# A change to a kernel

A Trainium2 kernel in raw Bass. Each change is traced through the code before it is run; then its result is given, and at the end why.

## The inputs

From the reference program:

~~~python
D_MODEL = 1024
BATCH = 1
SEQ = 512
DEPTH = 1
HEAD_DIM = 64
MIX_WIDTH = D_MODEL
RWKV_WIDTH = MIX_WIDTH // 2
FOX_WIDTH = MIX_WIDTH - RWKV_WIDTH
RWKV_HEADS = RWKV_WIDTH // HEAD_DIM
FOX_HEADS = FOX_WIDTH // HEAD_DIM
DECAY_LORA = 64
AAA_LORA = 64
GATE_LORA = 128
RWKV_IN = 3 * RWKV_WIDTH + DECAY_LORA + AAA_LORA + GATE_LORA
FOX_IN = 3 * FOX_WIDTH + FOX_HEADS
IN_WIDTH = RWKV_IN + FOX_IN
RWKV_SPLITS = [RWKV_WIDTH, 2 * RWKV_WIDTH, 3 * RWKV_WIDTH,
               3 * RWKV_WIDTH + DECAY_LORA, 3 * RWKV_WIDTH + DECAY_LORA + AAA_LORA]
FOX_SPLITS = [FOX_WIDTH, 2 * FOX_WIDTH, 3 * FOX_WIDTH]
Q_BLOCK = 128
N_EXPERTS = 32
TOP_K = 4
D_FF = D_MODEL
MOE_BLOCK = 128
SWIGLU_ALPHA = 1.702
SWIGLU_LIMIT = 7.0
RMS_EPS = 1e-5
RWKV_GN_EPS = 64e-5
kernel_name = "hymba_rwkv7_fox_moe_layer"
_drawn_inputs = setup_inputs
def setup_inputs(seed: int = 0) -> dict:
    key = jax.random.key(seed)
    ks = jax.random.split(key, 25)
    L = DEPTH
    f32 = jnp.float32
    def nrm(k, shape, scale):
        return scale * jax.random.normal(k, shape, f32)
    return {
        "x": jax.random.normal(ks[0], (BATCH, SEQ, D_MODEL), f32),
        "attn_norm_g": 1.0 + nrm(ks[1], (L, D_MODEL), 0.02),
        "w_in": nrm(ks[2], (L, D_MODEL, IN_WIDTH), D_MODEL ** -0.5),
        "rwkv_mu": jax.random.uniform(ks[3], (L, RWKV_IN), f32),
        "rwkv_w0": jax.random.uniform(ks[4], (L, RWKV_WIDTH), f32, -6.0, -0.5),
        "rwkv_w_up": nrm(ks[5], (L, DECAY_LORA, RWKV_WIDTH), 0.5 * DECAY_LORA ** -0.5),
        "rwkv_a0": nrm(ks[6], (L, RWKV_WIDTH), 0.5),
        "rwkv_a_up": nrm(ks[7], (L, AAA_LORA, RWKV_WIDTH), AAA_LORA ** -0.5),
        "rwkv_g_up": nrm(ks[8], (L, GATE_LORA, RWKV_WIDTH), GATE_LORA ** -0.5),
        "rwkv_k_k": 0.85 + nrm(ks[9], (L, RWKV_WIDTH), 0.02),
        "rwkv_k_a": 1.0 + nrm(ks[10], (L, RWKV_WIDTH), 0.02),
        "rwkv_r_k": nrm(ks[11], (L, RWKV_HEADS, HEAD_DIM), 0.1),
        "rwkv_ln_w": 1.0 + nrm(ks[12], (L, RWKV_WIDTH), 0.02),
        "rwkv_ln_b": nrm(ks[13], (L, RWKV_WIDTH), 0.01),
        "fox_f_bias": jax.random.uniform(ks[14], (L, FOX_HEADS), f32, 1.0, 4.0),
        "fox_out_g": 1.0 + nrm(ks[15], (L, FOX_WIDTH), 0.02),
        "w_out": nrm(ks[16], (L, MIX_WIDTH, D_MODEL), MIX_WIDTH ** -0.5),
        "ffn_norm_g": 1.0 + nrm(ks[17], (L, D_MODEL), 0.02),
        "router_w": nrm(ks[18], (L, D_MODEL, N_EXPERTS), D_MODEL ** -0.5),
        "router_b": nrm(ks[19], (L, N_EXPERTS), 0.01),
        "expert_w1": nrm(ks[20], (L, N_EXPERTS, D_MODEL, 2 * D_FF), D_MODEL ** -0.5),
        "expert_b1": nrm(ks[21], (L, N_EXPERTS, 2 * D_FF), 0.01),
        "expert_w2": nrm(ks[22], (L, N_EXPERTS, D_FF, D_MODEL), D_FF ** -0.5),
        "expert_b2": nrm(ks[23], (L, N_EXPERTS, D_MODEL), 0.01),
        "final_norm_g": 1.0 + nrm(ks[24], (D_MODEL,), 0.02),
    }
def setup_inputs(seed=0):
    import zlib
    import numpy as np
    out = dict(_drawn_inputs(seed))
    spreads = {}
    factors = {'rwkv_w_up': 2.772,
     'rwkv_k_k': 3.683,
     'rwkv_ln_w': 3.328,
     'rwkv_ln_b': 6.506,
     'expert_b1': 8.0,
     'expert_b2': 8.0,
     'final_norm_g': 2.852}
    for name, (base, spread) in spreads.items():
        noise = np.random.default_rng([zlib.crc32(name.encode()), seed]).standard_normal(out[name].shape)
        drawn = base * np.exp(spread * noise) if base else spread * noise
        out[name] = __import__('jax').numpy.asarray(drawn.astype(out[name].dtype))
    for name, factor in factors.items():
        out[name] = (out[name] * factor).astype(out[name].dtype)
    return out
~~~

## The kernel

This version passes the check below. Parts that the changes do not touch are left out, as marked.

~~~python
import concourse.bass as bass
from concourse import mybir
from contextlib import ExitStack
import math
def hymba_layer(nc, x, attn_norm_g, w_in, mu, w0, w_up, a0, a_up, g_up, k_k, k_a, r_k, ln_w, ln_b,
                f_bias, out_g, w_out, ffn_norm_g, router_w, router_b, w1, b1, w2, b2, final_norm_g, out):
    f32 = mybir.dt.float32
    f32r = mybir.dt.float32r
    bf16 = mybir.dt.bfloat16
    i32 = mybir.dt.int32
    u32 = mybir.dt.uint32
    ALU = mybir.AluOpType
    ACT = mybir.ActivationFunctionType
    AX = mybir.AxisListType.X
    P = 128
    T, D = x.shape[1], x.shape[2]
    TT, KT = T // P, D // P
    H, N = r_k.shape[1], r_k.shape[2]
    HW = H * N
    JT = HW // P
# ... lines 21 to 28 left out
    NS = 96
# ... lines 30 to 37 left out
    UNITS = W1U + W2U
# ... lines 39 to 47 left out
    DB = 1 << LOW
    ND = C // DB
    RMS_EPS, GN_EPS = 1e-5, 64e-5
    SPARE = P
# ... lines 52 to 54 left out
    h2_rows = nc.dram_tensor("h2_rows", [T + SPARE, D], f32).ap()
    x_sum = nc.dram_tensor("x_sum", [T + SPARE, D], f32).ap()
    ctx = ExitStack()
    with ctx:
        end_of = {}
        def sb(name, shape, dt=f32):
            tensor = ctx.enter_context(nc.sbuf_tensor(name, shape, dt))
            end_of[name] = nc.sbuf_base
            return tensor
        def rounded(name, owner, owner_words, first_word, shape):
            return nc.alloc_sbuf_tensor_at(name, shape, f32r, offset=end_of[owner] - 4 * (owner_words - first_word))
        def sem(name):
            return ctx.enter_context(nc.semaphore(name))
# ... lines 68 to 74 left out
        def region(t2d, off, size):
            return t2d[:, off:off + size]
# ... lines 77 to 119 left out
        KAR = per_chunk(*(region(m, 0, H * 2 * C).rearrange("p (h t) -> p h t", h=H) for m in (qkf, CTf)))
        BR = per_chunk(*(region(m, o, H * C).rearrange("p (h t) -> p h t", h=H) for m, o in ((qkf, 2 * H * C), (Lf, 0))))
        MV = per_chunk(region(qkf, 3 * H * C + HW, HW), region(Lf, H * C + HW, HW))
# ... lines 123 to 126 left out
        U = per_chunk(region(fv2, TT * HW + 2 * HW, HW), region(XTf, HW, HW))
        sbf = shiftbuf[:, :, :].rearrange("p b t -> p (b t)")
# ... lines 129 to 143 left out
        xg = region(ARf, 0, 2 * D).rearrange("p (b d) -> p b d", b=2)
# ... lines 145 to 161 left out
        onehot = region(BKf, 0, TT * TOPK * E).rearrange("p (t k e) -> p t k e", t=TT, e=E)
        slotk = region(BKf, CW, TT * TOPK * E).rearrange("p (t k e) -> p t k e", t=TT, e=E)
# ... lines 164 to 170 stand in the diff
        biasrows = region(ARf, 0, 2 * CW)
        VR = {}
# ... lines 173 to 216 left out
        fst = sb("fst", [P, H])
# ... lines 218 to 220 left out
        gst = sb("gst", [P, 3, H])
        iotaE = sb("iotaE", [P, E])
        iotaO = sb("iotaO", [P, NOVF])
        lane = sb("lane", [P, 2])
        iotaS = sb("iotaS", [P, NS])
# ... lines 226 to 230 left out
        tokid = sb("tokid", [P, TT], i32)
# ... lines 232 to 235 left out
        Msel = sb("Msel", [P, TT, E], bf16)
# ... lines 237 to 241 left out
        pos = sb("pos", [P, TT, E])
        fox_rms_of = pos[:, 0, :].rearrange("p (t h) -> p t h", t=TT)
# ... lines 244 to 247 left out
        ovf_row = sb("ovf_row", [NS, E])
        ovf_at = sb("ovf_at", [NS, E], i32)
# ... lines 250 to 255 stand in the diff
        gates_of = tok_gate[:, :, :, :].bitcast(f32)[:, :, :, 1]
        all_gates = sb("all_gates", [P, TT, 3, E])
# ... lines 258 to 263 left out
        idx = sb("idx", [NS, 2], i32)
        idy = sb("idy", [NS, 2], i32)
        banks = ctx.enter_context(nc.psum_tensor("banks", [P, 8, 512], f32))
        bank = [banks[:, b, :] for b in range(8)]
        turned = banks[:, 0:2, 0:4 * NS].rearrange("p b (k s) -> p b k s", s=NS)
# ... lines 269 to 274 stand in the diff
        x_in = [sem(f"x_in{t}") for t in range(TT)]
        vec_in = sem("vec_in")
# ... lines 277 to 284 left out
        dve_step = sem("dve_step")
# ... lines 286 to 334 left out
        h2_stored = [sem(f"h2_stored{t}") for t in range(TT)]
        idx_copied = sem("idx_copied")
# ... lines 337 to 349 left out
        ovf_full = sem("ovf_full")
# ... lines 351 to 357 stand in the diff
        waited = sem("waited")
        xg_loaded = [sem(f"xg_loaded{q}") for q in range(2)]
# ... lines 360 to 366 left out
        xt_full = sem("xt_full")
# ... lines 368 to 374 stand in the diff
        sig_ready = sem("sig_ready")
# ... lines 376 to 380 left out
        store_done = [sem(f"store_done{q}") for q in range(2)]
# ... lines 382 to 391 left out
        for tt in range(TT):
# ... lines 393 to 435 left out
        def prepare(tt):
            tokens = [("vt", tt), ("bt", tt), ("kt", tt)]
            masked = [("KAR", tt, g, jj) for jj in range(2) for g in range(2)] + [("BR", tt, g) for g in range(2)]
            return [("kt", tt)] if tt == 0 else tokens + masked
        def between(a, b):
            st, taken = [], 0
            for n, stage in enumerate(a):
                st.append(stage)
                while taken * len(a) < (n + 1) * len(b) and taken < len(b):
                    st.append(b[taken])
                    taken += 1
                if stage[0] == "fox":
                    st.append(("foxT", stage[1]))
            return st
        fox_stages = [("fox", i) for i in range(FOX_STEPS)]
        rwkv_stages = [("KAR", 0, g, 0) for g in range(2)] + [("fvT", JT - 1), ("fox", 0)] + [("KAR", 0, g, 1) for g in range(2)] + [("foxT", 0)] \
            + [("fox", 1)] + [("BR", 0, g) for g in range(2)] + [("foxT", 1)] + [("fox", 2)] + [("vt", 0), ("bt", 0)] + [("foxT", 2)] \
            + [("fox", 3), ("foxT", 3)]
        rwkv_stages += between(fox_stages[FOX_ALONE:], by_halves((0, 1)))
        recurrence = between(inversion((2, 3)),
# ... lines 456 to 468 stand in the diff
                        ("pos", 2), ("o", 3, 1), ("x0", 0), ("h2T", 3, 1), ("lg", 3), ("x0", 1),
                        ("pos", 3), ("x0", 2), ("x0", 3)]
        def turned_in(tt):
            t = tt % (TT - 1)
            return slice(t * P, (t + 1) * P)
        def inside(tt, half):
            return {(2, 0): 0, (3, 0): 1, (3, 1): 2}.get((tt, half))
        nth_of = {0: 0, 1: 0, "r": 0, "p": 0}
        for st in rwkv_stages:
# ... lines 478 to 504 left out
        def filled(eng, *name):
            b, n = plan[name]
            eng.wait_ge(bank_full[b], n + 1)
        def emptied(eng, *name):
            b, n = plan[name]
            eng.wait_ge(bank_free[b], n + 1)
        def free_of(name):
            return bank_free[plan[name][0]]
        def wait_lo(eng, i, n):
            eng.wait_ge(lo_ready, i * (2 * UNITS) + (n + 1 + RAW))
        def wait_used(eng, i, n):
            eng.wait_ge(unit_used, i * (2 * UNITS) + (n + 1 + HI))
# ... lines 517 to 529 left out
        def _(sp):
# ... lines 531 to 541 left out
            at = 0
            for src in (attn_norm_g, mu, w0, a0, k_k, k_a, None, out_g, ffn_norm_g):
                v = r_k[0].rearrange("h n -> (h n)") if src is None else src[0]
                n = v.shape[0] // P
                sp.dma_start(vec_rows[at:at + n, :], v.rearrange("(j p) -> j p", p=P)).then_inc(vec_in, 16)
# ... lines 547 to 558 left out
            def write_blocks(j):
                sp.wait_ge(scm_ready, j + 1)
                for k in range(ND):
                    at = slice(k * DB, (k + 1) * DB)
                    sp.dma_start(diag_in[j, k].rearrange("m r c -> r m c"), L_all[at, j, :, at]).then_inc(diag_written[j // 2], 16)
# ... lines 564 to 567 left out
            def write_inverses(f):
# ... lines 569 to 574 left out
                for k in range(ND):
                    at = slice(k * DB, (k + 1) * DB)
# ... lines 577 to 606 left out
            for r in range(FIRST):
                sp.sem_inc(raw_loaded[r], 16)
            for k in range(RAW - 2):
                load_w1(sp, 0, k, FIRST + k)
            for tt in range(TT):
# ... lines 612 to 618 left out
                sp.dma_start(h2_rows[tt * P:(tt + 1) * P, :], h2row[:, tt, :]).then_inc(h2_stored[tt], 16)
            for tt in range(TT):
                sp.wait_ge(h2_stored[tt], 16)
            sp.wait_ge(xt_full, 2)
# ... lines 623 to 655 left out
            for q in range(2):
                sp.wait_ge(store_done[q], npairs * 16 + 16)
# ... lines 658 to 665 left out
        def _(pool):
            steps = [0]
            def step(ins):
                steps[0] += 1
                ins.then_inc(pool_step, 1)
                pool.wait_ge(pool_step, steps[0])
# ... lines 672 to 678 left out
            pool.sem_inc(consts_ready, 1)
# ... lines 680 to 683 left out
            pool.sem_inc(consts_ready, 1)
# ... lines 685 to 716 left out
            pool.sem_inc(consts_ready, 1)
            step(nc.gpsimd.iota(iotaEi[:, :], pattern=[[1, E]], base=0, channel_multiplier=0))
            step(nc.gpsimd.iota(iotaOi[:, :], pattern=[[1, NOVF]], base=0, channel_multiplier=0))
            step(nc.gpsimd.iota(tokid[:, :], pattern=[[P, TT]], base=0, channel_multiplier=1))
            step(nc.gpsimd.iota(iotaSi[:, :], pattern=[[1, NS]], base=1, channel_multiplier=0))
            step(nc.gpsimd.tensor_copy(iotaS[:, :], iotaSi[:, :]))
            step(nc.gpsimd.tensor_copy(ones_b[:, :], stepm[:, OFF + P:OFF + 2 * P]))
            step(nc.gpsimd.tensor_copy(ahead_b[:, :], stepm[:, OFF - 1:OFF - 1 + P]))
            step(nc.gpsimd.tensor_copy(iotaE[:, :], iotaEi[:, :]))
# ... lines 726 to 731 stand in the diff
            step(nc.gpsimd.iota(zero_i[:, :, 0], pattern=[[0, E]], base=T, channel_multiplier=1))
            step(nc.gpsimd.tensor_copy(tok_gate[:, :, :, 0], tokid[:, :].unsqueeze(2).to_broadcast([P, TT, TOPK])))
            pool.sem_inc(consts_ready, 1)
# ... lines 735 to 737 left out
            for q, rows in enumerate((h2_rows, x_sum)):
                pool.dma_start(rows[T:T + SPARE, :], zrow).then_inc(store_done[q], 16)
# ... lines 740 to 744 left out
            def substitute(f, s):
# ... lines 746 to 750 left out
                if s == 1:
                    pool.sem_inc(diag_inverted[f], 1)
# ... lines 753 to 776 left out
            for st in rwkv_stages:
# ... lines 778 to 794 left out
                if kind == "yT" and tt >= 2:
                    scale_y(tt)
                if st in (("KAR", 1, 0, 0), ("KAR", 2, 0, 0)):
                    scale_y(tt - 1)
            filled(pool, "Y", TT - 1)
# ... lines 800 to 805 stand in the diff
                        slot_tokens, bass.IndirectOffsetOnAxis(ap=sloti[:, tt, k:k + 1], axis=0),
                        tok_gate[:, tt, k, :], None).then_inc(tokens_stored, 16)
            pool.wait_ge(tokens_stored, 16 * TT * TOPK)
# ... lines 809 to 820 stand in the diff
                pool.indirect_dma_start(xg[0:NS, q, :], None, h2_rows,
                                        bass.IndirectOffsetOnAxis(ap=idx[:, q:q + 1], axis=0))\
                    .then_inc(xg_loaded[q], 16)
            def add_rows(i, q, b, first=False):
                if first and q == 0:
                    pool.wait_ge(b2_in, 16 * TT)
                    pool.wait_ge(store_done[0], 16)
                nc.gpsimd.tensor_copy(idy[:, q:q + 1], idx_all[:, bass.ds(b, 1), 0]).then_inc(idy_copied, 1)
                pool.wait_ge(idy_copied, b + 2)
                pool.wait_ge(y_scaled, b + 2)
                pool.wait_ge(store_done[1 - q], i * 16 + 16 * q)
                pool.sem_inc(waited, 1)
# ... lines 833 to 841 stand in the diff
                pool.wait_ge(sums_started[tt], 16)
                pool.wait_ge(b2_taken, tt + 1)
                pool.dma_start(x_sum[tt * P:(tt + 1) * P, :], b2_rows[tt], accum_op=ALU.add).then_inc(b2_in, 16)
            add_rows(1, 0, 0, True)
            gather(4, 0)
            add_rows(1, 1, 1)
            def overflow_tokens(j, q, counted):
                nc.gpsimd.tensor_copy(ovf_col[:, q:q + 1], ovf_at[:, bass.ds(j, 1)]).then_inc(ovf_offset, 1)
                pool.wait_ge(ovf_offset, counted)
                pool.sem_inc(waited, 1)
                pool.indirect_dma_start(ovf_pair[:, q, :], None, slot_tokens,
                                        bass.IndirectOffsetOnAxis(ap=ovf_col[:, q:q + 1], axis=0)).then_inc(ovf_in, 16)
                pool.wait_ge(ovf_in, counted * 16)
                nc.gpsimd.tensor_copy(idx_all[:, bass.ds(j + E, 1), :], ovf_pair[:, q:q + 1, :]).then_inc(ovf_placed, 1)
                pool.wait_ge(ovf_placed, counted)
                pool.sem_inc(waited, 1)
# ... lines 858 to 876 left out
        def fox_out_T(act, qb):
# ... lines 878 to 880 left out
            ins.then_inc(free_of(("foT", qb)), 1)
        @block.scalar
        def _(act):
            steps = [0]
            def step(ins):
                steps[0] += 1
                ins.then_inc(act_step, 1)
                act.wait_ge(act_step, steps[0])
# ... lines 889 to 918 left out
            def v_transposed(j):
                filled(act, "fvT", j)
                if j == 0:
                    for q in range(2):
                        act.wait_ge(store_done[q], 16)
                    act.wait_ge(zeros_stored, 16 * (EXTRA + 1))
                nc.scalar.copy(foxv[:, :, j * P:(j + 1) * P], bank[plan[("fvT", j)][0]][:, :].rearrange("p (t c) -> p t c", t=TT))\
                    .then_inc(free_of(("fvT", j)), 1)
            def bonus_out(j):
                filled(act, "bonus", j)
                nc.scalar.copy(bonus[:, :, 2 * j:2 * j + 2], bank[plan[("bonus", j)][0]][:, 0:2 * TT].rearrange("p (t g) -> p t g", g=2))\
                    .then_inc(free_of(("bonus", j)), 1)
            act.wait_ge(vec_ready, 1)
            nth = 0
            for i, m in enumerate(U_ORDER):
# ... lines 934 to 937 left out
                if m < 14:
                    if nth >= 2:
                        act.wait_ge(mixed, nth - 1)
                    nc.scalar.copy(shiftbuf[:, nth % 2, 1:T + 1], src).then_inc(free_of(("u", m)), 1)
                    nth += 1
                elif m < 18:
                    nc.scalar.mul(fqk[:, 0, m - 14, :], src, float(N) ** -0.5).then_inc(free_of(("u", m)), 1)
                elif m < 22:
                    nc.scalar.copy(fqk[:, 1, m - 18, :], src).then_inc(free_of(("u", m)), 1)
                else:
# ... lines 948 to 951 left out
                    nc.scalar.copy(shiftbuf[:, m % 2, 1:T + 1], src).then_inc(free_of(("u", m)), 1)
                if m == 13:
# ... lines 954 to 956 left out
                    act.sem_inc(lora_ready, 1)
# ... lines 958 to 963 left out
                if m == 3:
                    act.wait_ge(consts_ready, 3)
                    for j in range(JT):
                        for nm, dst, bias in (("z", decay_s, "w0"), ("a", aT, "a0")):
                            filled(act, nm, j)
                            nc.scalar.activation(dst[:, j, :], bank[plan[(nm, j)][0]][:, :], ACT.Sigmoid,
                                                 bias=vec(bias, j)).then_inc(free_of((nm, j)), 1)
                if m == 11:
                    for tt in range(TT):
                        filled(act, "g", tt)
                        nc.scalar.copy(G[:, tt, :], bank[plan[("g", tt)][0]][:, :]).then_inc(free_of(("g", tt)), 1)
# ... lines 975 to 996 left out
            def exponentials(i):
# ... lines 998 to 1002 left out
                nc.scalar.activation(fP[:, i % 2, 0:keys], bank[i % 2][:, 0:keys], ACT.Exp, bias=nmx[:, i:i + 1],
                                     accum_out=rsum[:, i:i + 1]).then_inc(free_of(("S", qb, h)), 1)
# ... lines 1005 to 1010 left out
            def move(name, dst, src):
                filled(act, *name)
                nc.scalar.copy(dst, src).then_inc(free_of(name), 1)
# ... lines 1014 to 1024 left out
            for st in rwkv_stages:
# ... lines 1026 to 1054 left out
                elif kind == "o":
                    if st == ("o", TT - 1, 1):
                        filled(act, "o", TT - 1, 0)
                        act.sem_inc(hi_ready, FIRST)
# ... lines 1059 to 1093 left out
                elif kind == "MV":
                    move(st, MV[tt], ps)
                elif kind == "Y" and tt >= 2:
                    y_deviation(tt)
                elif kind == "yT":
                    if tt == 0:
                        act.wait_ge(ct_ready, 2 * NC * (LEVELS - LOW))
                    move(st, hT[:, 0:JT, tt * P:(tt + 1) * P], ps.rearrange("p (j t) -> p j t", j=JT))
            def x_high(b):
# ... lines 1103 to 1109 stand in the diff
            def act_high(b, dst=a_hi):
                act.wait_ge(at_full, b + 1)
                nc.scalar.copy(slots_of(dst), turned).then_inc(a_hi_ready, 1)
            def scale_rows(q, b, stores, i, n_after, src=y_banks):
                act.wait_ge(store_done[q], stores * 16)
                wait_used(act, i, n_after)
                nc.scalar.mul(ob[0:NS, q, :].rearrange("p (h f) -> p h f", h=2), src,
                              slot_gates[:, bass.ds(b, 1)]).then_inc(y_scaled, 1)
# ... lines 1118 to 1121 left out
            def block_work(i, q, last=False):
# ... lines 1123 to 1134 left out
                if not last:
                    x_high(b + 1)
            x_high_first()
            for k in range(2, W1U):
# ... lines 1139 to 1148 stand in the diff
                if tt < TT - 1:
                    act.wait_ge(sums_started[tt + 1], 16)
# ... lines 1151 to 1201 left out
        def _(pe):
            def begin(*name):
                b, n = plan[name]
                if n > 0:
                    pe.wait_ge(bank_free[b], n)
                return bank[b]
            def end(ins, *name):
                ins.then_inc(bank_full[plan[name][0]], 1)
            pe.sem_inc(unit_used, HI + FIRST)
# ... lines 1211 to 1287 left out
            def scores_of_two(i):
# ... lines 1289 to 1297 left out
                for g in range(2):
                    nc.tensor.matmul(ps[g][:, qb * P:keys], identb[:, :], causal[:, :], start=False, stop=False,
                                     skip_group_check=True)
                    end(nc.tensor.matmul(ps[g][:, 0:keys], selh[:, 2 * j + g, :], c3[:, 0:keys], start=False, stop=True,
                                         skip_group_check=True), "S", qb, 2 * j + g)
# ... lines 1303 to 1338 left out
            def token_tile_T(st, src):
                ps = begin(*st)
                for j in range(JT):
                    ins = nc.tensor.transpose(ps[:, j * P:(j + 1) * P], src(j), ident[:, :])
                end(ins, *st)
            def positions(tt):
                ps = begin("pos", tt)
                pe.wait_ge(sel_ready, tt + 1)
                for t2 in range(tt):
                    nc.tensor.matmul(ps[:, 0:E], ones_b[:, :], Msel[:, t2, :], start=(t2 == 0), stop=False, skip_group_check=True)
                ins = nc.tensor.matmul(ps[:, 0:E], ahead_b[:, :], Msel[:, tt, :], start=(tt == 0), stop=True, skip_group_check=True)
                if tt == TT - 1:
                    for t2 in range(TT):
# ... lines 1352 to 1357 stand in the diff
                        pe.wait_ge(bank_free[b], uses[b])
                    pe.sem_inc(xt_full, 1)
                if tt < TT - 1:
# ... lines 1361 to 1373 stand in the diff
                for n in range(4):
                    for b in blocks:
# ... lines 1376 to 1378 left out
            for st in rwkv_stages:
# ... lines 1380 to 1494 left out
                elif kind == "Y":
                    emptied(pe, "U", tt)
                    pe.wait_ge(scores_masked, 6 * tt + 6)
                    for h in range(H):
                        hv = slice(h * N, (h + 1) * N)
                        ins = nc.tensor.matmul(bank[7][:, hv], BR[tt][:, h, :], U[tt][:, hv], start=False, stop=True,
                                               skip_group_check=True)
# ... lines 1502 to 1508 left out
                elif kind == "o":
                    if st == ("o", 0, 0):
                        for qb in range(TT):
                            emptied(pe, "foT", qb)
                    if tt == 0:
                        pe.wait_ge(w_out_loaded[st[2]], 16)
                    emptied(pe, "yT", tt)
                    ps = begin(*st)
# ... lines 1517 to 1521 left out
                    end(ins, *st)
                elif kind == "pos":
                    if tt == TT - 1:
                        positions(tt)
                elif kind == "x0":
                    first_tokens(tt)
                elif kind == "h2T":
                    emptied(pe, "o", tt, st[2])
                    ps = begin(*st)
# ... lines 1531 to 1533 left out
                    end(ins, *st)
                elif kind == "lg":
                    pe.wait_ge(rw_ready, 1)
                    emptied(pe, "h2T", tt, 0)
                    ps = begin(*st)
# ... lines 1539 to 1561 left out
            def x_transposes(b, q, n):
                pe.wait_ge(xg_loaded[q], n * 16 + 16 * q)
                for k in range(KT):
                    ins = nc.tensor.transpose(bank[k // 4][:, (k % 4) * NS:(k % 4 + 1) * NS],
                                              xg[0:NS, q, k * P:(k + 1) * P], ident[0:NS, 0:NS])
                ins.then_inc(xt_full, 1)
# ... lines 1568 to 1629 left out
            pe.wait_ge(first_half_lo, 1)
            for k in range(W1U):
# ... lines 1632 to 1638 stand in the diff
                pe.wait_ge(hid_free, 1)
                for k in range(W1U):
                    if k == 4:
                        pe.wait_ge(hid_free, 2)
# ... lines 1643 to 1649 stand in the diff
                    if k == 5:
                        pe.wait_ge(a_lo_ready, 1)
                        x_transposes(2, 0, 1)
# ... lines 1653 to 1696 left out
        def _(dve):
            steps = [0]
            def step(ins):
                steps[0] += 1
                ins.then_inc(dve_step, 1)
                dve.wait_ge(dve_step, steps[0])
# ... lines 1703 to 1722 left out
            def take_transposed(name, tt, half):
                filled(dve, name, tt, half)
                b = plan[(name, tt, half)][0]
                nc.vector.tensor_copy(hT[:, half * 4:half * 4 + 4, turned_in(tt)],
                                      bank[b][:, :].rearrange("p (k t) -> p k t", k=4)).then_inc(free_of((name, tt, half)), 1)
            def split_transposed(tt):
                for half in range(2):
                    dve.wait_ge(h_hi_ready, 2 * tt + half + 1)
                    k = slice(half * 4, half * 4 + 4)
                    tensor_tensor(h_lo[:, k, tt * P:(tt + 1) * P],
                                  bank[plan[("hT", tt, half)][0]].rearrange("p (k t) -> p k t", k=4),
                                  h_hi[:, k, tt * P:(tt + 1) * P], ALU.subtract).then_inc(free_of(("hT", tt, half)), 1)
                    emptied(dve, "hT", tt, half)
                    dve.sem_inc(h_lo_ready, 1)
            dve.sem_inc(lo_ready, FIRST + RAW)
# ... lines 1738 to 1743 left out
            nc.vector.tensor_copy(vecT[:, 0:vrow], bank[0][:, 0:vrow]).then_inc(free_of(("vec",)), 1)
            emptied(dve, "vec")
            step(tensor_scalar(one_minus_ka, vec("ka"), -1.0, 1.0, ALU.mult, ALU.add))
            dve.sem_inc(vec_ready, 1)
# ... lines 1748 to 1754 left out
            def mix(nth, m):
# ... lines 1756 to 1764 left out
                nc.vector.scalar_tensor_tensor(dst, dst, vec("mu", m), cur, ALU.mult, ALU.add).then_inc(mixed, 1)
                dve.wait_ge(mixed, nth + 1)
            def take_squares(j):
                filled(dve, "ss", j)
                tensor_scalar(AR[:, j, :, 0:C], chunks_of(bank[plan[("ss", j)][0]][:, :]), 1e-24, None, ALU.max)\
                    .then_inc(free_of(("ss", j)), 1)
                emptied(dve, "ss", j)
                dve.sem_inc(kksum_ready, 1)
            rwkv_order = [m for m in U_ORDER if m < 14]
            for nth, m in enumerate(rwkv_order):
                mix(nth, m)
                if m == 0:
# ... lines 1777 to 1779 left out
                    tensor_scalar(fz[0], bank[plan[("ff",)][0]][0:H, :], fb[:, 0:1], None, ALU.add).then_inc(free_of(("ff",)), 1)
# ... lines 1781 to 1811 left out
            def take_lower(j):
                dve.wait_ge(elem_done, j + 1)
                for g in range(2):
                    filled(dve, "L", j, g)
                    tensor_tensor(L_all[:, j, g::2], bank[plan[("L", j, g)][0]].rearrange("p (q t) -> p q t", q=NC),
                                  maskSC[:, 0:C].unsqueeze(1).to_broadcast([P, NC, C]),
                                  ALU.mult).then_inc(free_of(("L", j, g)), 1)
                    emptied(dve, "L", j, g)
                dve.sem_inc(scm_ready, 1)
# ... lines 1821 to 1848 left out
            def fox_squares(qb):
# ... lines 1850 to 1855 left out
                nc.vector.tensor_reduce(fox_rms_of[:, qb, :], heads_of(fsq), AX, ALU.add).then_inc(fox_ms_ready, 1)
# ... lines 1857 to 1863 left out
            def y_scale(tt):
                dve.wait_ge(gn_std_ready, tt + 1)
                nc.vector.reciprocal(gst[:, 1, :], gst[:, 1, :]).then_inc(gn_rstd_ready, 1)
# ... lines 1867 to 1872 left out
            def fox_turn(i):
                if 1 <= i <= len(units):
# ... lines 1875 to 1878 left out
                    nc.vector.tensor_copy(fPT[:, (i - 1) % 2, 0:keys], bank[2][:, 0:keys])\
                        .then_inc(free_of(("PT", *units[i - 1])), 1)
# ... lines 1881 to 1888 left out
            def set_expert(q, e):
                nc.vector.tensor_copy(sel[:, q], expert_row[:, :, bass.ds(e, 1)].to_broadcast([P, 2, P]))\
                    .then_inc(sel_set, 1)
            def take_positions(tt):
                filled(dve, "pos", tt)
                ps = bank[plan[("pos", tt)][0]]
                if tt == TT - 1:
                    nc.vector.tensor_copy(cnt[:, :], ps[:, E:2 * E]).then_inc(dve_step, 1)
                    steps[0] += 1
# ... lines 1898 to 1904 stand in the diff
                dve.wait_ge(gates_ready, tt + 1)
                step(nc.vector.reciprocal(gsum[:, tt:tt + 1], gsum[:, tt:tt + 1]))
                step(nc.vector.tensor_reduce(slotf[:, tt, :], slotk[:, tt], AX, ALU.add))
                step(tensor_scalar(gates_of[:, tt, :], gate[:, tt, :], gsum[:, tt:tt + 1], None, ALU.mult))
                nc.vector.tensor_copy(sloti[:, tt, :], slotf[:, tt, :]).then_inc(slots_ready, 1)
            def dense_gates(tt):
                step(tensor_tensor(slotk[:, tt], onehot[:, tt], gates_of[:, tt].unsqueeze(2).to_broadcast([P, TOPK, E]), ALU.mult))
                step(nc.vector.tensor_reduce(all_gates[:, tt, 0, :], slotk[:, tt].rearrange("p k e -> p e k"), AX, ALU.add))
# ... lines 1913 to 1922 left out
            for st in rwkv_stages:
# ... lines 1924 to 1942 left out
                if kind == "XT":
# ... lines 1944 to 1952 left out
                    ins.then_inc(free_of(st), 1)
                elif kind == "KAR":
# ... lines 1955 to 1958 left out
                    tensor_tensor(parity(KAR[tt][:, 4 * jj:4 * jj + 4, :], g), ps.rearrange("p (h t) -> p h t", h=2),
                                  maskSC[:, :].unsqueeze(1).to_broadcast([P, 2, 2 * C]), ALU.mult).then_inc(free_of(st), 1)
                    emptied(dve, *st)
                    dve.sem_inc(scores_masked, 1)
                    if st in (("KAR", 1, 0, 0), ("KAR", 2, 0, 0)):
                        y_scale(tt - 1)
                elif kind == "BR":
                    filled(dve, *st)
                    tensor_tensor(parity(BR[tt], st[2]), four(ps), maskSC[:, C:2 * C].unsqueeze(1).to_broadcast([P, 4, C]),
                                  ALU.mult).then_inc(free_of(st), 1)
                    emptied(dve, *st)
                    dve.sem_inc(scores_masked, 1)
                elif kind == "U":
                    filled(dve, *st)
                    tensor_scalar(U[tt], ps, -1.0, None, ALU.mult).then_inc(free_of(st), 1)
                elif kind == "state":
                    filled(dve, *st)
                    dve.wait_ge(state_ready, tt + 1)
                    tensor_tensor(STt, STc, ps[:, 0:JT * N].rearrange("p (j v) -> p j v", j=JT), ALU.add)\
                        .then_inc(free_of(st), 1)
# ... lines 1979 to 1984 left out
                elif kind == "Y":
# ... lines 1986 to 1992 left out
                    tensor_tensor(yc, y, per_head(mean), ALU.subtract).then_inc(free_of(st), 1)
                    emptied(dve, *st)
                    step(tensor_tensor(yq, yc, yc, ALU.mult))
                    nc.vector.tensor_reduce(var, yq, AX, ALU.add).then_inc(gn_var_ready, 1)
                    if tt >= 2:
                        y_scale(tt)
                elif kind == "o":
# ... lines 2000 to 2002 left out
                    tensor_tensor(o, o, ps, ALU.add).then_inc(free_of(st), 1)
                    if st == ("o", TT - 1, 1):
# ... lines 2005 to 2008 left out
                        dve.sem_inc(gain_ready, 1)
# ... lines 2010 to 2035 left out
                elif kind == "pos":
                    take_positions(tt)
                    if tt < TT - 2:
                        take_slots(tt)
                elif kind == "lg":
                    if tt < TT - 1:
                        root(tt, 1)
                    filled(dve, *st)
                    nc.vector.scalar_tensor_tensor(lg[:, tt, :], ps[:, 0:E], ss[:, tt:tt + 1], rb[:, :], ALU.mult, ALU.add)\
                        .then_inc(free_of(st), 1)
# ... lines 2046 to 2050 left out
                    step(tensor_tensor(onehot[:, tt], iotaE[:, :].unsqueeze(1).to_broadcast([P, TOPK, E]),
                                       i8f[:, tt, 0:TOPK].unsqueeze(2).to_broadcast([P, TOPK, E]), ALU.is_equal))
# ... lines 2053 to 2057 left out
            def x_low(b):
                dve.wait_ge(x_hi_ready, b + 1)
                tensor_tensor(slots_of(x_lo), turned, slots_of(x_hi), ALU.subtract).then_inc(x_lo_ready, 1)
# ... lines 2061 to 2111 left out
            def overflow_tables():
# ... lines 2113 to 2115 left out
                step(tensor_scalar(ovf_row[:, :], ps[0:NS, 0:E], float(NS * E), lane[0:NS, 1:2], ALU.mult, ALU.add))
                step(tensor_tensor(ovf_row[:, :], ovf_row[:, :], ps[0:NS, E:2 * E], ALU.add))
                step(nc.vector.tensor_copy(ovf_at[:, :], ovf_row[:, :]))
                pair_no = extra[:, 0:NOVF // 2]
                step(tensor_scalar(pair_no, iotaO[:, 0:NOVF // 2], 2.0, ovf_end[:, E - 1:E], ALU.mult, ALU.is_lt))
                step(nc.vector.tensor_reduce(pairs_f[:, 0:1], pair_no, AX, ALU.add))
# ... lines 2122 to 2127 stand in the diff
            for k in range(1, W1U):
                low_part_of(0, FIRST + k)
                if k == 3:
                    for tt in range(TT):
# ... lines 2132 to 2142 stand in the diff
                    dve.wait_ge(gatesT_split, 1)
                    lo = gatesT[2 * E:3 * E, :]
# ... lines 2145 to 2216 left out
~~~

## The check

Each version is built for the chip and then run in the instruction-level simulator with its race detector on. The run must end, and the outputs must be finite and agree with the reference within bounds. A version can fail by a data race, a semaphore race, a deadlock, NaN or inf, wrong values, a read of memory that it has not written, or a refusal by the build. The simulator fills memory that was never written with NaN and refuses most reads of bytes that still belong to an earlier tile.

## Change 1, to the kernel above

~~~diff
--- before.py
+++ after.py
@@ -164,7 +164,7 @@
         gatesT = rounded("gatesT", "BK", BW, 2 * CW, [3 * E, T])
         b2r = rounded("b2r", "xs", TT * D, 0, [3 * E, D])
         b2_rows = [xs[:, 1, :], xs[:, 2, :], xs[:, 3, :], region(hTf, 2048, D)]
-        slot0 = region(sbf, 0, TT * NS).rearrange("p (t s) -> p t s", t=TT)
+        slot0, slot1 = (region(sbf, n * TT * NS, TT * NS).rearrange("p (t s) -> p t s", t=TT) for n in range(2))
         ob = region(hTf, 0, 2 * D).rearrange("p (b d) -> p b d", b=2)
         gfin = region(hTf, 2048, D)
         outb = [region(hTf, 3072, D), region(hTf, 0, D), region(hTf, D, D), region(ARf, 2 * D, D)]
@@ -250,6 +250,10 @@
         ovf_col = sb("ovf_col", [NS, 2], i32)
         ovf_pair = sb("ovf_pair", [NS, 2, 2], i32)
         pos0 = sb("pos0", [P, TT])
+        pos1 = gst[:, 2, 0:TT]
+        idx1_of = gst[0:NS, 2, TT:TT + 2]
+        spare_row = fst[:, 2:4]
+        id_and_one = sb("id_and_one", [P, TT, 2])
         extra = sb("extra", [P, E])
         slotf = sb("slotf", [P, TT, TOPK])
         tok_gate = sb("tok_gate", [P, TT, TOPK, 2], i32)
@@ -269,6 +273,7 @@
         hid = [banks[0:NS, 2 + 2 * p:4 + 2 * p, :].rearrange("p b (f s) -> p b f s", s=2) for p in range(2)]
         y_banks = banks[0:NS, 6:8, :]
         b2_banks = banks[:, 6:8, :]
+        idx1_sums = banks[0:NS, 7, 4 * NS:4 * NS + 2]
         first_turned = banks[:, 6:8, 0:4 * NS].rearrange("p b (k s) -> p b k s", s=NS)
         bank_full = [sem(f"bank_full{b}") for b in range(8)]
         bank_free = [sem(f"bank_free{b}") for b in range(8)]
@@ -351,7 +356,7 @@
         ovf_offset = sem("ovf_offset")
         ovf_in = sem("ovf_in")
         ovf_placed = sem("ovf_placed")
-        slot0_ready = sem("slot0_ready")
+        slots01_ready = sem("slots01_ready")
         rw_ready = sem("rw_ready")
         y_scaled = sem("y_scaled")
         sum_in = [sem(f"sum_in{t}") for t in range(TT)]
@@ -368,7 +373,7 @@
         x_hi_ready = sem("x_hi_ready")
         x_lo_ready = sem("x_lo_ready")
         sel_set = sem("sel_set")
-        first_half_turned = sem("first_half_turned")
+        first_sums = sem("first_sums")
         first_half_hi = sem("first_half_hi")
         first_half_lo = sem("first_half_lo")
         hid_free = sem("hid_free")
@@ -456,13 +461,13 @@
                              prepare(0) + [("MV", 0), ("U", 0), ("Yfrom", 0), ("state", 0), ("Y", 0)]
                              + prepare(1) + [("MV", 1), ("U", 1), ("yT", 0), ("Yfrom", 1), ("state", 1), ("Y", 1)]
                              + prepare(2))
-        for at, st in ((2, ("frms", 0)), (15, ("fscale", 0)), (17, ("fscale", 1)), (19, ("foT", 0)), (21, ("fscale", 2)),
-                       (23, ("foT", 1)), (25, ("fscale", 3)), (27, ("foT", 2)), (30, ("foT", 3))):
+        for at, st in ((2, ("frms", 0)), (21, ("fscale", 0)), (24, ("fscale", 1)), (27, ("foT", 0)), (28, ("fscale", 2)),
+                       (31, ("foT", 1)), (32, ("fscale", 3)), (35, ("foT", 2)), (38, ("foT", 3))):
             recurrence.insert(at, st)
         assert recurrence.index(("Y", 0)) < recurrence.index(("foT", 0)) < recurrence.index(("foT", TT - 1)) < recurrence.index(("yT", 0))
         rwkv_stages += recurrence
-        rwkv_stages += [("MV", 2)] + between(prepare(3), [("U", 2), ("Yfrom", 2), ("state", 2), ("yT", 1), ("Y", 2)])
-        rwkv_stages += [("MV", 3), ("U", 3), ("o", 0, 0), ("Yfrom", 3), ("o", 0, 1), ("yT", 2), ("Y", 3),
+        rwkv_stages += [("MV", 2)] + between(prepare(3), [("U", 2), ("Yfrom", 2), ("state", 2), ("Y", 2), ("yT", 1)])
+        rwkv_stages += [("MV", 3), ("o", 0, 0), ("U", 3), ("Yfrom", 3), ("o", 0, 1), ("yT", 2), ("Y", 3),
                         ("o", 1, 0), ("h2T", 0, 0), ("h2T", 0, 1), ("o", 1, 1), ("lg", 0), ("yT", 3),
                         ("pos", 0), ("o", 2, 0), ("h2T", 1, 0), ("h2T", 1, 1), ("o", 2, 1), ("lg", 1),
                         ("h2T", 2, 0), ("h2T", 2, 1), ("pos", 1), ("o", 3, 0), ("lg", 2), ("h2T", 3, 0),
@@ -726,6 +731,10 @@
             step(nc.gpsimd.tensor_copy(iotaO[:, :], iotaOi[:, :]))
             step(nc.gpsimd.tensor_copy(lane[:, 0:1], tokid[:, 0:1]))
             step(nc.gpsimd.tensor_tensor(lane[:, 1:2], lane[:, 0:1], iotaS[:, E - 1:E], ALU.mult))
+            step(nc.gpsimd.tensor_copy(id_and_one[:, :, 0], tokid[:, :]))
+            step(nc.gpsimd.memset(id_and_one[:, :, 1], 1.0))
+            step(nc.gpsimd.tensor_scalar(spare_row[:, 0:1], lane[:, 0:1], -1.0, -float(T), ALU.mult, ALU.add))
+            step(nc.gpsimd.tensor_scalar(spare_row[:, 1:2], lane[:, 0:1], float(T), None, ALU.add))
             step(nc.gpsimd.memset(dinv, 0.0))
             select(dinv, [[0, 2], [1, DB], [-1, DB]], ALU.not_equal, 1.0, 0, 0)
             step(nc.gpsimd.memset(zero_i, 0))
@@ -800,6 +809,15 @@
             pool.wait_ge(y_ready, TT)
             pool.wait_ge(zeros_stored, 16 * (EXTRA + 1))
             for tt in range(TT):
+                if tt == TT - 1:
+                    for t2 in range(TT):
+                        pool.wait_ge(h2_stored[t2], 16)
+                    for q in range(2):
+                        pool.wait_ge(store_done[q], 16)
+                    pool.wait_ge(idx_copied, 1)
+                    pool.sem_inc(waited, 1)
+                    pool.indirect_dma_start(xg[0:NS, 1, :], None, h2_rows,
+                                            bass.IndirectOffsetOnAxis(ap=idx[:, 1:2], axis=0)).then_inc(xg_loaded[1], 16)
                 pool.wait_ge(slots_ready, tt + 1)
                 for k in range(TOPK):
                     pool.indirect_dma_start(
@@ -809,12 +827,9 @@
             pool.dma_start(idx_all[:, 0:E, :], slot_tokens[0:NS * E, :].rearrange("(s e) a -> s e a", e=E)).then_inc(idx_in, 16)
             pool.wait_ge(bias_split, 3)
             pool.wait_ge(idx_in, 16)
-            for tt in range(TT):
-                pool.wait_ge(h2_stored[tt], 16)
-            def gather(b, q, reused=True):
-                if reused:
-                    pool.wait_ge(xt_full, b)
-                    pool.sem_inc(waited, 1)
+            def gather(b, q):
+                pool.wait_ge(xt_full, b)
+                pool.sem_inc(waited, 1)
                 nc.gpsimd.tensor_copy(idx[:, q:q + 1], idx_all[:, bass.ds(b, 1), 0]).then_inc(idx_copied, 1)
                 pool.wait_ge(idx_copied, b)
                 pool.sem_inc(waited, 1)
@@ -833,9 +848,6 @@
                 pool.indirect_dma_start(x_sum, bass.IndirectOffsetOnAxis(ap=idy[:, q:q + 1], axis=0),
                                         ob[0:NS, q, :], None, compute_op=ALU.add).then_inc(store_done[q], 16)
             pool.sem_inc(idy_copied, 1)
-            for q in range(2):
-                pool.wait_ge(store_done[q], 16)
-            gather(1, 1, False)
             gather(2, 0)
             gather(3, 1)
             for tt in range(TT):
@@ -1103,7 +1115,7 @@
                 act.wait_ge(xt_full, b + 2)
                 nc.scalar.copy(slots_of(x_hi), turned).then_inc(x_hi_ready, 1)
             def x_high_first():
-                act.wait_ge(first_half_turned, 1)
+                act.wait_ge(first_sums, 2)
                 nc.scalar.copy(slots_of(x_hi)[:, 0], first_turned[:, 0]).then_inc(first_half_hi, 1)
                 act.wait_ge(xt_full, 2)
                 nc.scalar.copy(slots_of(x_hi)[:, 1], first_turned[:, 1]).then_inc(x_hi_ready, 1)
@@ -1139,10 +1151,10 @@
                 high_part(0, FIRST + k)
             act.wait_ge(gates_set, TT)
             sigmoid(0, FIRST, 0, 0)
+            x_high(1)
             for u in range(3):
                 high_part(0, UNITS + u)
             sigmoid(0, FIRST, 0, 1)
-            x_high(1)
             act.sem_inc(y_scaled, 1)
             def take_b2(tt):
                 act.wait_ge(b2_full, tt + 1)
@@ -1352,6 +1364,12 @@
                         ins = nc.tensor.matmul(ps[:, E:2 * E], ones_b[:, :], Msel[:, t2, :], start=False, stop=(t2 == TT - 1),
                                                skip_group_check=True)
                 end(ins, "pos", tt)
+            def first_indices(tt):
+                pe.wait_ge(slots01_ready, 2 * tt + 2)
+                ins = nc.tensor.matmul(idx1_sums, slot1[:, tt, :], id_and_one[:, tt, :], start=False, stop=(tt == TT - 1),
+                                       skip_group_check=True)
+                if tt == TT - 1:
+                    ins.then_inc(first_sums, 1)
             def first_tokens(tt):
                 if tt == 0:
                     for b in range(6, 8):
@@ -1361,13 +1379,17 @@
                     pe.wait_ge(hrow_ready, TT + tt + 1)
                 else:
                     pe.wait_ge(rows_scaled, 1)
-                pe.wait_ge(slot0_ready, tt + 1)
+                if tt > 0:
+                    first_indices(tt)
+                pe.wait_ge(slots01_ready, 2 * tt + 1)
                 for k in range(KT):
                     ins = nc.tensor.matmul(bank[6 + k // 4][:, (k % 4) * NS:(k % 4 + 1) * NS], h2row[:, tt, k * P:(k + 1) * P],
                                            slot0[:, tt, :], start=(tt == 0 and k % 4 == 0), stop=(tt == TT - 1),
                                            skip_group_check=True)
                     if tt == TT - 1 and k == KT // 2 - 1:
-                        ins.then_inc(first_half_turned, 1)
+                        ins.then_inc(first_sums, 1)
+                if tt == 0:
+                    first_indices(tt)
                 if tt == TT - 1:
                     ins.then_inc(xt_full, 1)
             def block_transposes(ps, tt, hf, blocks):
@@ -1632,7 +1654,8 @@
                 if k == 2:
                     pe.wait_ge(x_lo_ready, 1)
                 w1_unit(0, FIRST + k, k, 0, True)
-            x_transposes(1, 1, 0)
+                if k == 6:
+                    x_transposes(1, 1, 0)
             def first_block():
                 pe.wait_ge(x_lo_ready, 2)
                 pe.wait_ge(sel_set, 2)
@@ -1643,7 +1666,7 @@
                     w1_unit(0, UNITS + k, k, 1)
                     if k == 0:
                         gate_transposes()
-                    if k == 1:
+                    if k == 2:
                         act_transposes(0)
                     if k in (3, 4, 5, 6):
                         b2_product(k - 3)
@@ -1898,7 +1921,9 @@
                 nc.vector.tensor_copy(pos[:, tt, :], ps[:, 0:E]).then_inc(free_of(("pos", tt)), 1)
                 emptied(dve, "pos", tt)
                 step(nc.vector.scalar_tensor_tensor(pos0[:, tt:tt + 1], pos[:, tt, 0:1], 1.0, Msel[:, tt, 0:1], ALU.add, ALU.mult))
-                tensor_scalar(slot0[:, tt, :], iotaS[:, :], pos0[:, tt:tt + 1], None, ALU.is_equal).then_inc(slot0_ready, 1)
+                tensor_scalar(slot0[:, tt, :], iotaS[:, :], pos0[:, tt:tt + 1], None, ALU.is_equal).then_inc(slots01_ready, 1)
+                step(nc.vector.scalar_tensor_tensor(pos1[:, tt:tt + 1], pos[:, tt, 1:2], 1.0, Msel[:, tt, 1:2], ALU.add, ALU.mult))
+                tensor_scalar(slot1[:, tt, :], iotaS[:, :], pos1[:, tt:tt + 1], None, ALU.is_equal).then_inc(slots01_ready, 1)
             def take_slots(tt):
                 step(nc.vector.scalar_tensor_tensor(slotm[:, tt, :], pos[:, tt, :], float(E), iotaE[:, :], ALU.mult, ALU.add))
                 step(tensor_tensor(slotk[:, tt], onehot[:, tt], slotm[:, tt].unsqueeze(1).to_broadcast([P, TOPK, E]), ALU.mult))
@@ -2122,6 +2147,11 @@
                 step(tensor_scalar(pairs_f[:, 1:2], pairs_f[:, 0:1], float(E // 2), None, ALU.add))
                 step(nc.vector.tensor_copy(pairs_i[:, :], pairs_f[:, 1:2]))
                 dve.sem_inc(tables_ready, 1)
+            dve.wait_ge(first_sums, 1)
+            step(nc.vector.tensor_copy(idx1_of[:, :], idx1_sums))
+            step(nc.vector.scalar_tensor_tensor(idx1_of[:, 0:1], idx1_of[:, 1:2], spare_row[0:NS, 0:1], idx1_of[:, 0:1],
+                                                ALU.mult, ALU.add))
+            tensor_scalar(idx[:, 1:2], idx1_of[:, 0:1], spare_row[0:NS, 1:2], None, ALU.add).then_inc(idx_copied, 1)
             take_slots(TT - 1)
             x_low_first()
             step(nc.vector.memset(a_lo[:, :, NS:].bitcast(f32), 0.0))
@@ -2132,11 +2162,11 @@
                         dense_gates(tt)
             wait_used(dve, 0, FIRST + 3)
             swiglu(0, 0, True)
+            x_low(1)
             for u in range(2):
                 low_part_of(0, UNITS + u)
             wait_used(dve, 0, UNITS - 1)
             swiglu(0, 1, True)
-            x_low(1)
             for u in range(2, UNITS):
                 low_part_of(0, UNITS + u)
                 if u == 4:
~~~

### Trace

1. The diff in order.
   - `slot1` is a second 384-word view of `sbf`.
   - `pos1` and `idx1_of` are views of `gst`, `spare_row` is a view of `fst`, and `id_and_one` is a new 32-byte tile.
   - `idx1_sums` is bank 7, partitions 0-95, columns 384-385.
   - `slot0_ready` becomes `slots01_ready`, and `first_half_turned` becomes `first_sums`.
   - The stage list is reordered around `fscale`, `foT`, `yT` and `o`.
   - Pool builds four constants, and the block-1 gather moves before the last token scatter.
   - ACT waits `first_sums` 2, and `x_high(1)` moves up.
   - PE gets `first_indices`; `x_transposes(1, 1, 0)` moves after k = 6; `act_transposes(0)` moves to k = 2.
   - DVE makes `slot1`, computes `idx[:, 1:2]`, and `x_low(1)` moves up.

2. Index arithmetic. `spare_row` holds -(p+512) and p+512. A filled slot gives id + 1·(-(p+512)) + p+512 = id. An empty slot gives 0 + 0 + p+512, a spare row of at most 607, inside T + 128 = 640. All values are integers below 2^24, so the cast is exact. The operands are legal: one PSUM input, `[P,1]` scalars, and Pool touching SBUF only.

3. Counts of `slots01_ready`. Each tile adds 2: `slot0` brings it to 2tt+1 and `slot1` to 2tt+2. `first_tokens` waits for 1, 3, 5, 7 and `first_indices` for 2, 4, 6, 8. All increments come from DVE in its order, so the counts agree.

4. Written bits of bank 7. At tt = 0 the k = 4 matmul has `start` true and clears the bank over all four quadrants. `first_indices(0)` comes after it, finds columns 384-385 clear and overwrites. Tiles 1, 2 and 3 then add. The sums are right.

5. `first_sums`. At tt = 3 PE adds 1 after the index product and 1 after k = 3. By the Trainium skill's TensorE page matmuls complete in program order, so value 1 means the index sum is done and value 2 means bank 6 is done.

6. Does DVE's read of `idx1_sums` stay clear of PE? DVE waits `first_sums` 1 and copies from bank 7. After that product PE's only wait is `slots01_ready` 7, already met. It runs k = 0..3 in bank 6, then k = 4..7 in bank 7 on the same quadrants. No line holds k = 4 for the copy. The Trainium skill's PSUM page says that different columns of one bank and quadrant still collide. Four matmuls give slack in time but no order. This is a possible bank conflict.

7. `idx_copied`. DVE gives 1, Pool waits 1 and gathers, and `gather(2, 0)` adds its own and waits 2. Pool adds only after meeting DVE's increment, so the former sequence holds. The new gather waits four `h2_stored` and both `store_done`, so its rows and the zero rows have landed.

8. Does the earlier gather lose a wait? `xg` is `region(ARf, 0, 2 * D)` and `biasrows` is `region(ARf, 0, 2 * CW)`, both starting at word 0. `pool.wait_ge(bias_split, 3)` used to stand before the block-1 gather and now stands after it. The readers of `biasrows` are left out, so DVE's `idx_copied` may or may not come after them. This stays open and carries little weight.

9. Deadlock around the moved transposes. After k = 6 PE waits `xg_loaded[1]` 16. That needs DVE's index, which needs only `first_sums`, and DVE's block stands before `take_slots`. ACT then gets `xt_full` 3, DVE gets `x_hi_ready` 2, and PE's `x_lo_ready` 2 follows. No cycle shows. Banks 0 and 1 are read by `x_high(1)` and `x_low(1)` before `first_block` passes `x_lo_ready` 2, so `act_transposes(0)` is covered.

10. Layout of the w1 units. `hid[0]` is banks 2-3 and `hid[1]` is banks 4-5, 1024 columns each, for 2·D_FF = 2048. DVE waits `wait_used(dve, 0, FIRST + 3)` before `swiglu(0, 0, True)`, so units 0..3 finish the first half. `first_block` takes `hid_free` 1 before k = 0 and `hid_free` 2 at k = 4, which agrees. `x_lo_ready` 1 is needed first at k = 2, so units 0-1 read the first four K tiles and units 2-3 the last four. Units 4..7 then repeat this for the second half, and unit 7 still reads block 0's transposed rows, its last K tiles.

11. Who overwrites those rows now? `x_high(b)` is printed whole: `act.wait_ge(xt_full, b + 2)`, then `nc.scalar.copy(slots_of(x_hi), turned)`. The destination has no block index, so b = 0 and b = 1 share the buffer. For b = 1 it waits `xt_full` 3: 1 from the `sem_inc`, 2 from `first_tokens(3)`, 3 from `x_transposes(1, 1, 0)`.

12. Order before the change. PE issued k = 0..7, then the transposes, so `xt_full` 3 followed unit 7 in PE's completion order. ACT also stood behind `sigmoid(0, FIRST, 0, 1)`. Unit 7's reads were finished.

13. Order after the change. PE issues units 0..6, then `x_transposes(1, 1, 0)`, whose last transpose makes `xt_full` 3, then `w1_unit(0, FIRST + 7, 7, 0, True)`. ACT has passed only `sigmoid(0, FIRST, 0, 0)`, which concerns the first half. It starts copying block 1 into `x_hi` while PE enters unit 7 with `x_hi` as an operand.

14. Could another line close this? ACT's high parts for unit 7 are issued earlier, in `for k in range(2, W1U)`, so they order unit 7's weights and not its reads. `sigmoid(0, FIRST, 0, 1)` now follows `x_high(1)`. PE's wait on `x_lo_ready` 2 comes after unit 7. No printed line holds ACT for unit 7.

15. The same for `x_lo`. DVE runs `swiglu(0, 0, True)`, then `x_low(1)`, which waits only `x_hi_ready` 2 and writes `x_lo`. `wait_used(dve, 0, UNITS - 1)` now comes later. Unit 7 can be reading `x_lo` then, so a second unordered pair exists.

16. Weighing. The `x_hi` write against unit 7's read follows from program order on every schedule, since the releasing increment precedes unit 7. The bank 7 copy is a second fault of the same kind, and the `bias_split` question is unresolved. Values for block 0 could also come out mixed, but the race detector should report the unordered access first. The remaining doubt is that the body of `w1_unit` is left out. The forecast is a data race.

Verdict before the run: it fails with a data race (chance of passing: 14 in 100).

### Result

The version failed with a data race.

~~~text
PsumBankConflict: PSUM bank conflict (core 0): DVE READ(banks) and the earlier PE WRITE(banks) both use PSUM bank 7, partitions 0-31, and nothing orders them: the earlier instruction is PE instruction #2059 and engine DVE is only synchronized with PE instructions through #2051.
Prior Instruction I-5466 :  PE Matmult out=[dt.float32@banks_set+3872:[[4096, 128], [1, 96]]] in=[dt.float32@shiftbuf_set+288:[[1026, 128], [1, 96]], dt.float32@slots_set+16256:[[24576, 128], [1, 128]]] start_tensor_calc=False stop_tensor_calc=True tile_size=(128, 128) tile_position=(0, 0)  update:S[xt_full]++1
Current Instruction I-8592 : DVE TensorCopy wait:S[first_sums]>=1 out=[dt.float32@gst_set+20:[[24, 96], [1, 2]]] in=[dt.float32@banks_set+3968:[[4096, 96], [1, 2]]]  update:S[dve_step]++1
~~~

## Trying a fix

Step 6 found this: DVE's copy at word 3968, column 384 of bank 7, meets PE #2059, k = 7 at 3872; first_sums 1 reaches only #2051. PE must wait for DVE before k = 4. Steps 11-15's x_hi and x_lo overwrite is mended with it.

~~~diff
--- before.py
+++ after.py
@@ -1152,4 +1152,5 @@
             act.wait_ge(gates_set, TT)
             sigmoid(0, FIRST, 0, 0)
+            wait_used(act, 0, UNITS - 1)
             x_high(1)
             for u in range(3):
@@ -1389,4 +1390,5 @@
                     if tt == TT - 1 and k == KT // 2 - 1:
                         ins.then_inc(first_sums, 1)
+                        pe.wait_ge(idx_copied, 1)
                 if tt == 0:
                     first_indices(tt)
~~~

PE reaches k = 4 only after DVE's copy, and DVE needs only first_sums 1, so no cycle shows. Pool adds to idx_copied after meeting DVE's 1, so the count is safe. ACT now copies block 1 after unit 7, and x_low(1) follows through x_hi_ready; unit 7's weight parts are issued earlier. Left-out users of biasrows, fst and gst may hide another race, the main remaining risk. Chance of passing: 69 in 100.

The patched version passed the check.

The patched version passed, so the second hunk, PE's wait on `idx_copied` 1, cures the reported conflict; it was not run on a chip. "PE must wait for DVE before k = 4" is too strong: a product in another free bank would also do. The wait also covers the two DVE steps after the copy. The ACT hunk was not tested alone, rests on the left-out `w1_unit`, and gives up `x_high(1)` beside unit 7.

## Why change 1 failed

The deciding rule is in the message and in the Trainium skill's PSUM page: accesses of two engines to one bank and quadrant must be ordered, whatever the columns.

Before the change nothing read bank 7 inside the group: ACT's copy of `first_turned[:, 1]` waited for `xt_full` 2, which comes with the last matmul.

A chip is exposed too. If the accesses overlap, that page gives `PSUM_COLLISION` and mostly wrong reads, here of row indices. Not run.

The trace in hindsight. The outcome was right but ranked on another cause: steps 11 to 16 put the `x_hi` overwrite first, while the message names the bank 7 copy, which step 6 had traced correctly. Step 6's "a possible bank conflict" is too weak: no line orders k = 4..7 with the copy on any schedule. Step 16 ranks that copy second, though the checker stopped there.

The `x_hi` and `x_lo` faults of steps 11 to 15 are likely real but were never reported, and rest on the left-out `w1_unit`. The patched version closes them in the same try, so no run shows them alone. Step 8's doubt did not turn into a failure: the patched version leaves `bias_split` where the change put it and passed.

To carry over. When a small product is added to a PSUM bank that still has matmuls of another group to come, check that the reader is ordered with every later matmul into that bank and quadrant, not just after the product it reads: either its wait covers the last of them, or they wait for the read. Check another engine's reads of that bank and quadrant in the same way.
